# A change to a kernel

A Trainium2 kernel in Tile. Each change is traced through the code before it is run; then its result is given, and at the end why.

## The inputs

From the reference program:

~~~python
D_MODEL = 1024
BATCH = 1
SEQ = 1024
DEPTH = 1
CHUNK = 64
D_MIX = D_MODEL
LRU_WIDTH = D_MIX // 4
LRU_HEADS = 4
LRU_HEAD_DIM = LRU_WIDTH // LRU_HEADS
CONV_WIDTH = 4
LRU_C = 8.0
FOX_WIDTH = D_MIX // 2
FOX_HEAD_DIM = 64
FOX_HEADS = FOX_WIDTH // FOX_HEAD_DIM
Q_BLOCK = 128
RWKV_WIDTH = D_MIX - LRU_WIDTH - FOX_WIDTH
RWKV_HEAD_DIM = 64
RWKV_HEADS = RWKV_WIDTH // RWKV_HEAD_DIM
DECAY_RANK = 32
AAA_RANK = 32
GATE_RANK = 64
N_GROUPS = 4
EXPERTS_PER_GROUP = 4
N_EXPERTS = N_GROUPS * EXPERTS_PER_GROUP
TOP_K = 2
D_EXPERT = 256
NORM_EPS = 1e-6
GN_EPS = 64e-5
LRU_COLS = 2 * LRU_WIDTH
FOX_COLS = 3 * FOX_WIDTH + FOX_HEADS
RWKV_COLS = 3 * RWKV_WIDTH + DECAY_RANK + AAA_RANK + GATE_RANK
D_IN = LRU_COLS + FOX_COLS + RWKV_COLS
kernel_name = 'hybrid_rglru_fox_rwkv7_hiermoe'
~~~

The reference program's inputs, by name, type and shape:

~~~text
x: float32 [1, 1024, 1024]
norm1_g: float32 [1, 1024]
w_in: float32 [1, 1024, 2952]
conv_w: float32 [1, 4, 256]
conv_b: float32 [1, 256]
lru_wa: float32 [1, 4, 64, 64]
lru_ba: float32 [1, 256]
lru_wx: float32 [1, 4, 64, 64]
lru_bx: float32 [1, 256]
lru_lambda: float32 [1, 256]
lru_norm_g: float32 [1, 256]
fox_fb: float32 [1, 8]
fox_qnorm_g: float32 [1, 64]
fox_knorm_g: float32 [1, 64]
fox_norm_g: float32 [1, 512]
rwkv_mu: float32 [1, 896]
rwkv_w0: float32 [1, 256]
rwkv_w2: float32 [1, 32, 256]
rwkv_a0: float32 [1, 256]
rwkv_a2: float32 [1, 32, 256]
rwkv_g2: float32 [1, 64, 256]
rwkv_kk: float32 [1, 256]
rwkv_ka: float32 [1, 256]
rwkv_rk: float32 [1, 4, 64]
rwkv_ln_g: float32 [1, 256]
rwkv_ln_b: float32 [1, 256]
w_out: float32 [1, 1024, 1024]
norm2_g: float32 [1, 1024]
router_gw: float32 [1, 1024, 4]
router_gb: float32 [1, 4]
router_ew: float32 [1, 1024, 16]
router_eb: float32 [1, 16]
exp_w_gate: float32 [1, 16, 1024, 256]
exp_w_up: float32 [1, 16, 1024, 256]
exp_w_down: float32 [1, 16, 256, 1024]
~~~

## The kernel

This version passes the check below. Parts that the changes do not touch are left out, as marked.

~~~python
import math
from contextlib import ExitStack
import numpy as np
import concourse.bass as bass
import concourse.tile as tile
from concourse import mybir
from concourse._compat import with_exitstack
F32 = mybir.dt.float32
F16 = mybir.dt.float16
BF16 = mybir.dt.bfloat16
I32 = mybir.dt.int32
AF = mybir.ActivationFunctionType
ALU = mybir.AluOpType
AX = mybir.AxisListType
PSUM = bass.MemoryType.PSUM
DRAM = bass.MemoryType.DRAM
IOA = bass.IndirectOffsetOnAxis
P = 128
S = 1024
D = 1024
NT = S // P
NK = D // P
CH = 64
NCH = S // CH
NE = 16
CAP = 192
EPS = 1e-6
GN_EPS = 64e-5
EXPW = math.exp(-0.5)
WS = 256.0
LS = 64.0
NQ = 7
W3 = 1.6
W2 = 1.0
FMC = (((7, 0),), ((7, 1),), ((6, 0),), ((6, 1), (0, 0)), ((5, 0),), ((5, 1), (1, 0)), ((4, 0),), ((4, 1), (2, 0)), ((3, 0),))
FMT = ((2,), (4,), (0, 5), (0, 2, 7), (1, 3, 5, 7), (0, 1, 3, 5, 6))
NPS = ()
FSM = False
WC = 0.75
WT = (31.0, 28.0)
FX = (11.0, 0.5, 1e9)
W0 = 2.0
W1 = 3.0
PSPL = True
PLO = True
HPO = 3000
NEW = 6
MTI = 2
SQV = (1, 3, 5, 7)
HFO = (0,)
MK = (4, 7)
WEX = {0: 0}
LOP = 0
NEST = 5
NES2 = 0
GOE = 4
PWX = ((0, 1), (1, 1), (1, 2))
PF = 3
GB = 3
OB = 4
TSC = {0: (4, 5), 2: (6, 7), 4: (8, 9), 6: (10, 11), 8: (12, 13), 10: (14, 15)}
OSC = 4.0
OLG = 2
FST = 0
LST = 1
WU0 = 12
WU1 = 0
WU2 = 0
RHP = 200
RPT = ((0, 5), (5, 7), (7, 8))
LGB = 1
OFP = (4, 12, 20)
OF2 = (14, 20, 24)
OHP = 200
OHP2 = 60
PSH = 12.0 * math.log(2.0)
PV = {}
_c = 0
for _n, _w in (("mu", 7), ("w0", 2), ("a0", 2), ("kk", 2), ("ka", 2), ("rk", 2), ("lng", 2), ("lnb", 2),
               ("cw", 8), ("cb", 2), ("ba", 2), ("bx", 2), ("lam", 2), ("lg", 2), ("fg", 4), ("g1", 8)):
    PV[_n] = _c
    _c += _w
NPV = _c
BR = {}
_c = 0
for _n, _w in (("g2", 1024), ("fb", 8), ("qn", 64), ("kn", 64), ("gb", 4), ("eb", 16)):
    BR[_n] = (_c, _c + _w)
    _c += _w
NBR = _c
CF = {}
_c = 0
for _n, _w in (("id", 128), ("m0", 192), ("m1", 192), ("tri", 128), ("ones", 128), ("tin", 512),
               ("hb", 128), ("b2", 2), ("si", 64), ("tokid", 8),
               ("trash", 2), ("half", 1), ("lim", 8), ("mq", 128), ("mk", 128), ("iota", 256)):
    CF[_n] = (_c, _c + _w)
    _c += _w
NCF = _c
NC0 = CF["mq"][0]
@with_exitstack
def hybrid_layer(ctx: ExitStack, tc: tile.TileContext, d, out, dbg=None, stop=99):
    nc = tc.nc
    V, A, G, PE = nc.vector, nc.scalar, nc.gpsimd, nc.tensor
    cnt = [0]
    def T(pool, shape, dt, tag, bufs=None):
        cnt[0] += 1
        kw = {} if bufs is None else {"bufs": bufs}
        return pool.tile(shape, dt, tag=tag, name=f"{tag}_{cnt[0]}", **kw)
    def pool(name, side=None, bufs=1, **kw):
        return tc.tile_pool(name=name, bufs=bufs, side=side, reuse_waits="tile", **kw)
    def dump(name, ap):
        if dbg is not None and name in dbg:
            nc.sync.dma_start(dbg[name], ap)
    cms = {}
    def opn(name, side=None):
        cms[name] = pool(name, side)
        return cms[name].__enter__()
    def cls(*names):
        for n in names:
            cms.pop(n).__exit__(None, None, None)
    def opnp(name, side=None):
        cms[name] = tc.tile_pool(name=name, bufs=1, space=PSUM, reuse_waits="tile", side=side)
        return cms[name].__enter__()
    pc = ctx.enter_context(pool("pc"))
    py = opn("py")
    psA = opnp("psA", "right")
    psH = opnp("psH")
    pd = ctx.enter_context(tc.tile_pool(name="pd", bufs=1, space=DRAM))
    pbn = [0]
    def PB():
        return T(psA, [P, 512], F32, "pb", bufs=4)
    def PB2():
        return [PB(), PB()]
    HS = (slice(0, 512), slice(512, 1024))
    wz = T(pc, [P, 512], F16, "wz")
    G.memset(wz, 0.0)
    def warm(ps, n):
        for _ in range(n):
            PE.matmul(ps[:, 0:512], wz[:, 0:P], wz, start=True, stop=True)
# ... lines 139 to 148 left out
    def wload(src):
        st = T(pw, [P, NK, P], F32, "wst", bufs=3)
        nc.sync.dma_start(st, src)
        return st
# ... lines 153 to 164 left out
    def C(n):
        return cf[:, CF[n][0]:CF[n][1]]
    def vec(n, i=0):
        return pv[:, PV[n] + i:PV[n] + i + 1]
# ... lines 169 to 171 left out
    def B(n):
        return brow[:, BR[n][0] - 1024:BR[n][1] - 1024]
    lrf = T(px, [P, 3, 256], F32, "lrf")
    nc.sync.dma_start(lrf, d["lrw"])
    lrw = T(pc, [P, 4, 256], F16, "lrw")
    A.activation(lrw[:, 0:3], lrf, AF.Copy, scale=WS)
    V.scalar_tensor_tensor(lrw[32:64, 0:2], lrf[32:64, 0:2], WS, lrw[32:64, 0:2], op0=ALU.mult, op1=ALU.subtract)
    V.scalar_tensor_tensor(lrw[64:128, 3], lrf[64:128, 2], WS, lrw[64:128, 2], op0=ALU.mult, op1=ALU.subtract)
# ... lines 180 to 207 left out
    yT = [None] * NK
    def split(src, hi, lo, scale=1.0, pool=False):
        if pool:
            G.tensor_scalar(src, src, scale, None, op0=ALU.mult)
            A.copy(hi, src)
            G.tensor_tensor(lo, src, hi, op=ALU.subtract)
        else:
            A.activation(hi, src, AF.Copy, scale=scale)
            V.scalar_tensor_tensor(lo, src, scale, hi, op0=ALU.mult, op1=ALU.subtract)
    def inv_sqrt(dst, src, scale, bias, tmp):
        A.activation(tmp, src, AF.Sqrt, scale=scale, bias=bias)
        V.reciprocal(dst, tmp)
    def softplus(dst, u, n, pl, pin=False):
        au = T(pl, [P, n], F32, "sp_a")
        V.tensor_scalar(au, u, -1.0, None, op0=ALU.mult)
        V.tensor_tensor(au, au, u, op=ALU.max)
# ... lines 224 to 228 left out
        V.tensor_scalar(den, e, 2.0, None, op0=ALU.add)
        V.reciprocal(den, den)
        z = T(pl, [P, n], F32, "sp_z")
        V.tensor_tensor(z, e, den, op=ALU.mult)
        z2 = T(pl, [P, n], F32, "sp_z2")
        V.tensor_tensor(z2, z, z, op=ALU.mult)
# ... lines 235 to 239 left out
        V.tensor_tensor(acc, acc, z, op=ALU.mult)
        V.tensor_scalar(den, u, 0.0, None, op0=ALU.max)
        V.tensor_tensor(dst, den, acc, op=ALU.add)
# ... lines 243 to 268 left out
                V.scalar_tensor_tensor(hT[q // 2][:, 1, k, tl], ps[:, j * 256:(j + 1) * 256], vec("g1", k),
                                       hT[q // 2][:, 0, k, tl], op0=ALU.mult, op1=ALU.subtract)
# ... lines 271 to 279 left out
    V.tensor_scalar(p8, spl, 8.0, None, op0=ALU.mult)
# ... lines 281 to 283 left out
        st = wsts.pop(i) if i in wsts else wload(d["wt"][i])
# ... lines 285 to 297 left out
    def shifted(ps, i, dst):
        for hf in range(2):
            A.activation(dst[:, HS[hf]], ps[hf], AF.Copy, scale=omu[:, i:i + 1])
        for lo, hi, src in ((1, 512, ps[0][:, 0:511]), (512, 513, ps[0][:, 511:512]), (513, S, ps[1][:, 0:511])):
            V.scalar_tensor_tensor(dst[:, lo:hi], src, mu2[:, i:i + 1], dst[:, lo:hi], op0=ALU.mult, op1=ALU.add)
    pr = opn("pr", "right")
    def RA():
        return T(psR, [P, 1024], F32, "ra", bufs=1)
    def RB():
        return T(psR, [P, 512], F32, "rb", bufs=2)
    def Q(shape=None, dt=F32, bufs=NQ):
        return T(pr, shape or [P, S], dt, "q4", bufs=bufs)
# ... lines 310 to 314 left out
    def mm2(ps, lhsT, rhs_t, lo, hi):
        for hf in range(2):
            PE.matmul(ps[hf] if isinstance(ps, list) else ps[:, HS[hf]], lhsT, rhs_t[lo:hi, HS[hf]], start=True, stop=True)
    def c3(ap):
        return ap.rearrange("p (c t) -> p c t", c=NCH)
    def low_rank():
        ps = yield from inproj_T(0)
        lr = Q()
        shifted(ps, 0, lr)
        A.activation(lr[0:32], lr[0:32], AF.Tanh)
        A.activation(lr[64:128], lr[64:128], AF.Sigmoid)
        for j, (a, b, c) in enumerate(((0, 32, 64), (32, 64, 64), (64, 128, 0))):
            A.activation(ls[a:b, j], lr[a:b], AF.Copy, scale=LS)
            V.scalar_tensor_tensor(ls[c:c + b - a, j], lr[a:b], LS, ls[a:b, j], op0=ALU.mult, op1=ALU.subtract)
        V.tensor_copy(ls[32:64, 0], ls[0:32, 0])
        V.tensor_copy(ls[0:32, 1], ls[32:64, 1])
    def in_k(ct, res, mids={}):
        kt_ = T(pr, [P, S], F32, "kraw")
        ps = yield from inproj_T(1 + 3 * ct, mids)
        shifted(ps, 1 + 3 * ct, kt_)
        res[ct] = [kt_, None, None]
    def in_r(ct, res, mids={}):
        rt_ = T(pr, [P, S], F32, "rraw")
        ps = yield from inproj_T(2 + 3 * ct, mids)
        shifted(ps, 2 + 3 * ct, rt_)
        res[ct][1] = rt_
    def in_v(ct, res, mids={}):
        vt_ = T(pr, [P, CH + S], F32, "vt")
        G.memset(vt_[:, 0:CH], 0.0)
        ps = yield from inproj_T(3 + 3 * ct, mids)
        shifted(ps, 3 + 3 * ct, vt_[:, CH:])
        res[ct][2] = vt_
    def rwkv(ct, res):
        cs = slice(ct * P, (ct + 1) * P)
        kt_ = res[0]
        kk = Q()
        A.activation(kk, kt_, AF.Copy, scale=vec("kk", ct))
# ... lines 352 to 366 left out
        A.activation(sg, ps, AF.Sigmoid, bias=vec("w0", ct), scale=1.0 / (LS * WS))
# ... lines 368 to 372 left out
        at = Q()
        A.activation(at, ps, AF.Sigmoid, bias=vec("a0", ct), scale=1.0 / (LS * WS))
        gin = sg
        A.activation(gin, cum, AF.Exp, scale=-EXPW)
# ... lines 377 to 379 left out
        A.activation(ginv, cum, AF.Exp, scale=EXPW)
# ... lines 381 to 384 left out
        V.tensor_tensor(kk, kk, ps, op=ALU.mult)
# ... lines 386 to 389 left out
        V.tensor_tensor(kk, kk, at, op=ALU.mult)
        for i in range(2):
            V.tensor_tensor(bk[i][:, :, 0, :], c3(kk)[:, 8 * i:8 * i + 8], c3(ginv)[:, 8 * i:8 * i + 8], op=ALU.mult)
        A.activation(at, at, AF.Identity, scale=vec("ka", ct), bias=oka[:, ct:ct + 1])
        V.tensor_tensor(kt_, kt_, at, op=ALU.mult)
# ... lines 395 to 473 left out
        on = uv
# ... lines 475 to 477 left out
        st = T(pr, [P, 3, NCH], F32, "gnst")
# ... lines 479 to 494 left out
        def out4(g):
            for c in range(4 * g, 4 * g + 4):
                PE.matmul(yps[:, c * CH:(c + 1) * CH], on[c // 8][:, c % 8].rearrange("p h v -> p (h v)"), C("si"),
                          start=True, stop=True)
# ... lines 499 to 539 left out
        V.tensor_tensor(yr, yr, bv, op=ALU.add)
# ... lines 541 to 548 left out
    NL = 6
    def L():
        return T(pa4, [P, S], F32, "a4", bufs=NL)
    xcs, gis, rs_, ges, hss = {}, {}, {}, {}, {}
    def lru_x(ct):
        ps = yield from inproj_T(7 + ct)
        raw = rs_[ct] = L()
        for hf in range(2):
            A.copy(raw[:, HS[hf]], ps[hf])
        xc = xcs[ct] = L()
        A.activation(xc, raw, AF.Identity, scale=cws[:, 6 + ct:7 + ct], bias=vec("cb", ct))
        for j in range(3):
            sh = 3 - j
            V.scalar_tensor_tensor(xc[:, sh:], raw[:, 0:S - sh], cws[:, 2 * j + ct:2 * j + ct + 1], xc[:, sh:],
                                   op0=ALU.mult, op1=ALU.add)
    def gate_a(ct):
        ps = PB2()
        mm2(ps, wab[:, ct], xcs[ct], 0, P)
        for hf in range(2):
            A.activation(rs_[ct][:, HS[hf]], ps[hf], AF.Sigmoid, bias=vec("ba", ct))
        yield 1.7
    def gate_b(ct):
        ps = PB2()
        mm2(ps, wxb[:, ct], xcs[ct], 0, P)
        gi = gis[ct] = L()
        for hf in range(2):
            A.activation(gi[:, HS[hf]], ps[hf], AF.Sigmoid, bias=vec("bx", ct))
        lru_scan(ct)
        yield 1.7
    def lru_scan(ct):
        xc, r, gi = xcs[ct], rs_[ct], gis[ct]
        V.tensor_tensor(gi, gi, xc, op=ALU.mult)
        tau = xc
        A.activation(tau, r, AF.Tanh, scale=p8[:, ct:ct + 1])
        A.activation(r, r, AF.Exp, scale=m8[:, ct:ct + 1])
        a2 = L()
        A.activation(a2, r, AF.Square)
        V.scalar_tensor_tensor(tau, a2, 1.0, tau, op0=ALU.add, op1=ALU.mult)
        A.activation(tau, tau, AF.Sqrt)
        V.tensor_tensor(gi, gi, tau, op=ALU.mult)
        hss[ct] = a2
        V.tensor_tensor_scan(a2, r, gi, 0.0, op0=ALU.mult, op1=ALU.add)
    def lru_out(ct):
        ps = yield from inproj_T(9 + ct)
        r = rs_[ct]
        for hf in range(2):
            A.activation(r[:, HS[hf]], ps[hf], AF.Gelu_apprx_tanh, scale=1.0 / WS)
        V.tensor_tensor(hss[ct], hss[ct], r, op=ALU.mult)
# ... lines 597 to 599 left out
    def lru_norm():
        sqs = []
        for ct in range(2):
            sq = L()
            A.activation(sq, hss[ct], AF.Square)
            sqs.append(sq)
        G.tensor_tensor(sqs[0], sqs[0], sqs[1], op=ALU.add)
        yield 0.01
        lst["sqs"] = sqs
    def lru_norm1():
        sqs = lst["sqs"]
        pn = PB()
        for t in range(NT):
            PE.matmul(pn[:, t:t + 1], sqs[0][:, t * P:(t + 1) * P], C("ones")[:, 0:1], start=True, stop=True)
        inv_sqrt(lrs, pn[:, 0:NT], 1.0 / 256, epsb[:, 0:1], ltm)
        rb = sqs[0]
        A.copy(rb.rearrange("p (t c) -> p t c", t=NT), lrs.unsqueeze(2).to_broadcast([P, NT, P]))
        yield 2.0
    def lru_norm2():
        rb = lst["sqs"][0]
        for hf in range(2):
# ... lines 621 to 637 left out
    V.tensor_scalar(gqk, gqk, 0.125, None, op0=ALU.mult)
# ... lines 639 to 722 left out
        V.tensor_scalar(bia, ncq, PSH, None, op0=ALU.add)
# ... lines 724 to 728 left out
    def forget3():
        cst = fst["cst"]
        pst = PB().bitcast(F16)[:, 0:S]
        for t in range(NT):
            PE.transpose(pst[0:16, t * P:(t + 1) * P], cst[:, t].rearrange("p h r -> p (h r)"), id16)
        crow = T(pa4, [16, S], F16, "crow")
        V.tensor_copy(crow, pst[0:16, :])
        nc.sync.dma_start(crd, crow)
        yield 0.5
    ins, nxt = {}, {}
    wo = [None] * 4
    def wload_o(i):
        w = wo[i] = T(pw, [P, 2, 2, D], F16, "w16", bufs=2)
        for j in range(2):
            st = T(pw, [P, D], F32, "wst", bufs=3)
            nc.sync.dma_start(st, d["wo"][i][:, j])
            split(st, w[:, 0, j], w[:, 1, j], WS)
    mxs = {}
    def fload0():
        qk = fst["qk"] = T(pa4, [P, 2, S], F16, "a4", bufs=NL)
        mxs[0] = T(pa4, [P, 2, NT], F32, "mx0")
        nc.sync.dma_start(qk[:, 0], qd[:, 0, :], transpose=True)
        nc.sync.dma_start(qk[:, 1], kd.rearrange("s h c -> s (h c)")[:, 64:192], transpose=True)
        nc.sync.dma_start(qk[64:68, 0], d["qr"][0])
        nc.sync.dma_start(qk[64:66, 1], crd[0:2, :])
        nc.sync.dma_start(qk[66:68, 1], d["qr"][1, 2:4])
        yield 0.01
    def fmax0(*cs):
        q0, k0 = fst["qk"][:, 0], fst["qk"][:, 1]
        ps, o = PB(), 0
# ... lines 759 to 768 left out
    def wo_first():
        wload_o(0)
        yield 0.01
# ... lines 772 to 799 left out
        def dfill(t):
            while t > 0:
                c = next(dn, None)
                if c is None:
                    return
                t -= c
# ... lines 806 to 819 left out
    def FB(tag, dt=F32, bufs=1):
        t = T(psF if tag in ("s", "ob") else psM, [P, 512], F32, tag, bufs=bufs)
        return t if dt == F32 else t.bitcast(dt)
    KPL = (0, 2, 4, 6, 8, 10)
    KHV = (3, 7)
    KHP = ()
    MAXO = (0, 1, 2, 3, 4, 5, 6, 7)
    MXO, SHA, SHB, PRI = -2, 7, 9, 2
    LAG, FST = 3, 1
    FIL = (2, 2, 2, 2, 2, 2, 2, 2, 2, 2, 2, 2)
    NSB, NM, NO, NOP = 2, 2, 2, 2
    ops_, obs, pvs = {}, {}, {}
    def vload(i, j):
        nc.sync.dma_start(vst[i][j].rearrange("p t h c -> p t (h c)"),
                            vd[512 * i:512 * i + 512, 4 * j:4 * j + 4].rearrange("(t p) h c -> p t (h c)", p=P))
    def fox_pre(h, first=False):
        q3, k1, k2, ql, kh = (T(pf, [P, S], F16, n, bufs=b) for n, b in (("q3", 3), ("k1", 3), ("k2", 2), ("ql", 2), ("kh", 3)))
        sm = nc.scalar if first and FSM else nc.sync
# ... lines 838 to 851 left out
    def fox_max(h, qt, tag="m", nb=NM):
        q3, k1 = ops_[h][0:2]
        n = (qt + 1) * P
        for i, s0 in enumerate(range(0, n, 512)):
            s1 = min(n, s0 + 512)
            sp = FB(tag, bufs=nb)[:, 0:s1 - s0]
            PE.matmul(sp, q3[0:68, qt * P:(qt + 1) * P], k1[0:68, s0:s1], start=True, stop=(s1 < n))
            if s1 == n:
                PE.matmul(sp[:, s1 - s0 - P:s1 - s0], idb, mqb, start=False, stop=True)
            V.tensor_reduce(mxs[h][:, i, qt:qt + 1], sp, axis=AX.X, op=ALU.max)
    def fox_shift(h, tag="m", nb=NM):
        mx = mxs[h][:, 0]
        V.tensor_tensor(mx[:, 4:8], mx[:, 4:8], mxs[h][:, 1, 4:8], op=ALU.max)
        mst = T(pf, [P, NT, 4], F16, "mst", bufs=2)
        G.memset(mst[:, :, 0:2], 64.0)
        V.tensor_scalar(mst[:, :, 2], mx, -1.0 / 64, None, op0=ALU.mult)
        V.scalar_tensor_tensor(mst[:, :, 3], mx, -1.0 / 64, mst[:, :, 2], op0=ALU.mult, op1=ALU.subtract)
        yield
        ps = FB(tag, F16, bufs=nb)
        for t in range(NT):
            PE.transpose(ps[64:68, t * P:(t + 1) * P], mst[:, t], id16)
        A.copy(ops_[h][0][64:68, :], ps[64:68, :])
    SEGS = [(0, kt) for kt in range(4)] + [(1, kt) for kt in range(NT)]
    def fox_av(h, seg):
        i, kt = SEGS[seg]
        q3, _, k2, ql, kh = ops_[h]
# ... lines 878 to 881 left out
        sp = FB("s", bufs=NSB)[:, 0:n]
# ... lines 883 to 887 left out
        A.activation(pfx, sp, AF.Exp, bias=bia[:, kt, h:h + 1])
# ... lines 889 to 897 left out
        (G if seg in KPL else V).tensor_tensor(ptl, pfx, pth, op=ALU.subtract)
# ... lines 899 to 958 left out
        for _ in fox_shift(0, "s", NSB):
# ... lines 960 to 967 left out
    psM = opnp("psM", "right")
    def rnorm(tq, h):
        if h < 7:
            return
        ts = slice(4 * tq, 4 * tq + 4)
        V.tensor_reduce(orr[:, 0, ts], oss[:, ts], axis=AX.X, op=ALU.add)
        inv_sqrt(orr[:, 2, ts], orr[:, 0, ts], 1.0 / 512, epsb[:, 0:1], orr[:, 1, ts])
        V.tensor_scalar(orr[:, 2, ts], orr[:, 2, ts], 1.0 / (WS * OSC), None, op0=ALU.mult)
    def otrans(c, tq):
        ps = FB("op", bufs=NOP)
        for ti in range(4):
            PE.transpose(ps[:, ti * P:(ti + 1) * P], oal[tq][:, ti, c * P:(c + 1) * P], ident)
        qs = slice(tq * 512, (tq + 1) * 512)
        A.activation(yT[2 + c][:, 0, qs], ps, AF.Copy, scale=fg4[:, c:c + 1])
        V.scalar_tensor_tensor(yT[2 + c][:, 1, qs], ps, fg4[:, c:c + 1], yT[2 + c][:, 0, qs], op0=ALU.mult, op1=ALU.subtract)
    TRS = {}
# ... lines 984 to 991 left out
        def at(u, f):
            sched.setdefault(max(u, 0), []).append(f)
# ... lines 994 to 1020 left out
        for _ in fill:
# ... lines 1022 to 1027 left out
    def PO(tag, dt=F32, bufs=2):
        t = T(psO, [P, 512], F32, tag, bufs=bufs)
        return t if dt == F32 else t.bitcast(dt)
    pk = opn("pk", "right")
    pe = opn("pe", "right")
    pt = opn("pt")
    wx = {}
# ... lines 1035 to 1037 left out
    G.memset(wsb, WS)
    def wexp(e, pool_=False):
        r = wx.setdefault(e, [])
        for i in range(len(r), 3):
            n = (3 * e + i - NEW) % (NEST + NES2)
            if 3 * e + i >= NEW and n >= NEST:
                st = T(pms[0], [P, 2048], F32, "est2", bufs=NES2)
                if ges[0] < NES2:
                    ges[0] += 1
                    G.tensor_copy(st[:, 0:1], ges[1])
            else:
                st = T(pe, [P, 2048], F32, "est", bufs=NEST)
            src = d["wgu"][e, i].rearrange("p k c -> p (k c)") if i < 2 else d["wdn"][e].rearrange("p k c -> p (k c)")
            nc.sync.dma_start(st, src)
            w = T(pe, [P, 2, 2048], F16, "e16", bufs=NEW)
            sc = WS if e < GOE else go
            if (e, i) in PWX:
                G.tensor_tensor(st, st, wsb.to_broadcast([P, 2048]), op=ALU.mult)
                G.tensor_copy(w[:, 0], st)
                G.tensor_tensor(w[:, 1], st, w[:, 0], op=ALU.subtract)
            else:
                A.activation(w[:, 0], st, AF.Copy, scale=sc)
                V.scalar_tensor_tensor(w[:, 1], st, sc, w[:, 0], op0=ALU.mult, op1=ALU.subtract)
            r.append(w)
# ... lines 1062 to 1075 left out
    nc.sync.dma_start(out[S:S + P, :], zt)
    nc.sync.dma_start(out[S + P:S + CAP, :], zt[0:CAP - P])
    td = T(pd, [S, 2 * D], F16, "td")
    lg = T(pk, [P, NT, 20], F32, "lg")
    def R(*shape):
        cnt[0] += 1
        return pt.tile([P] + list(shape), F32, tag=f"r{cnt[0]}", name=f"r{cnt[0]}")
    cmps = {}
    for n in {b - a for a, b in RPT}:
        cmps[n] = R(5 * n, 16)
        G.memset(cmps[n], 0.0)
    M16 = T(pk, [P, NE, NT], F16, "M16")
    posm = T(pk, [P, NE, NT], F32, "posm")
    oh0 = T(pk, [P, NT, 256], F16, "oh0")
    iota16 = T(pk, [P, 256], F16, "iota16")
    G.tensor_copy(iota16, sio)
    go = T(pk, [P, 1], F32, "go")
    info = T(pk, [P, NE, NT, 5], F16, "info")
    G.tensor_copy(info[:, :, :, 0], C("tokid").unsqueeze(1).to_broadcast([P, NE, NT]))
    G.memset(info[:, :, :, 1], 1.0)
    s2 = T(pt, [P, 4, NT], F32, "s2")
    HF = [slice(0, 512), slice(512, 1024)]
    tws = {}
    def out_tile(t, fill):
        qs = slice(t * P, (t + 1) * P)
        if t in WEX:
            wexp(WEX[t])
# ... lines 1103 to 1105 left out
        for hf in range(2):
            for k in order:
                for yi, wi in ((0, 0), (0, 1), (1, 0)):
                    PE.matmul(ps[:, HF[hf]], yT[k][:, yi, qs], wo[k // 2][:, wi, k % 2, HF[hf]],
                              start=(k == order[0] and yi == 0 and wi == 0), stop=(k == order[-1] and yi == 1))
                    n += 1
                    if n in (OFP if t > OLG else OF2):
# ... lines 1113 to 1118 left out
        for hf in range(2):
# ... lines 1120 to 1122 left out
        def squares():
            sq = T(pw, [P, D], F32, "wst", bufs=3) if t == NT - 1 else tf
            for hf in range(2):
                A.activation(sq[:, HF[hf]], x1[:, HF[hf]], AF.Square, accum_out=s2[:, hf, t:t + 1])
                if hf == 0:
                    V.tensor_scalar(s2[:, 2, t:t + 1], s2[:, 0, t:t + 1], 1.0 / D, EPS, op0=ALU.mult, op1=ALU.add)
            inv_sqrt(s2[:, 3, t:t + 1], s2[:, 1, t:t + 1], 1.0 / D, s2[:, 2, t:t + 1], s2[:, 0, t:t + 1])
# ... lines 1130 to 1137 left out
        if t == NT - 1:
            V.tensor_scalar(s2[:, 0, t:t + 1], s2[:, 3, t:t + 1], 1.0 / WS, None, op0=ALU.mult)
            t16 = T(pw, [P, 2, 2, D], F16, "w16", bufs=2)[:, 0]
            A.activation(tf, tf, AF.Copy, scale=s2[:, 3, t:t + 1])
            A.copy(t16[:, 0], tf)
            for hf in range(2):
# ... lines 1144 to 1149 left out
        for hf in range(2):
# ... lines 1151 to 1155 left out
    def logits(t):
        t16 = tws.pop(t)
        tT = T(pw, [P, 2, NK, P], F16, "wst", bufs=3)
        for hf in range(2):
# ... lines 1160 to 1169 left out
        ps = PO("lg", bufs=LGB)
        for k in range(NK):
            for hi in range(2):
                PE.matmul(ps[:, 0:40 - 20 * hi], tT[:, hi, k], wr16[:, k, 0:2 - hi].rearrange("p s c -> p (s c)"),
                          start=(k == 0 and hi == 0), stop=(k == NK - 1 and hi == 1))
        sc = s2[:, 0, t:t + 1] if t == NT - 1 else 1.0 / WS
        V.scalar_tensor_tensor(lg[:, t], ps[:, 20:40], sc, brow[:, BR["gb"][0] - 1024:BR["eb"][1] - 1024],
                               op0=ALU.mult, op1=ALU.add)
        V.scalar_tensor_tensor(lg[:, t], ps[:, 0:20], sc, lg[:, t], op0=ALU.mult, op1=ALU.add)
        yield
    def onehot(e, oh, tiles):
        for t in tiles:
            V.tensor_scalar(oh[:, t], iota16, posm[:, e, t:t + 1], None, op0=ALU.is_equal)
    def te(ap, t0, t1):
        return ap[:, :, t0:t1].rearrange("p e t -> p t e")
    def select(t0, t1):
        n = t1 - t0
        L = lg[:, t0:t1].rearrange("p t (q e) -> p (t q) e", e=4)
        cm = cmps[n]
        c4 = cm.rearrange("p q (i j) -> p q i j", j=4)
        sh = [P, 5 * n, 2, 2]
        lo, hi, ev, od = L[:, :, 0:2], L[:, :, 2:4], L[:, :, 0:4:2], L[:, :, 1:4:2]
        V.tensor_tensor(c4[:, :, 2:4, 0:2], lo.unsqueeze(2).to_broadcast(sh), hi.unsqueeze(3).to_broadcast(sh),
                        op=ALU.is_ge)
        V.tensor_tensor(c4[:, :, 0:2, 2:4], hi.unsqueeze(2).to_broadcast(sh), lo.unsqueeze(3).to_broadcast(sh),
                        op=ALU.is_gt)
        V.tensor_tensor(cm[:, :, 4:15:10], ev, od, op=ALU.is_ge)
        V.tensor_tensor(cm[:, :, 1:12:10], od, ev, op=ALU.is_gt)
        rk = R(n, 5, 4)
        V.tensor_reduce(rk.rearrange("p t q e -> p (t q) e"), c4, axis=AX.X, op=ALU.add)
        sel = R(n, 4)
        V.tensor_scalar(sel, rk[:, :, 0], 0.0, None, op0=ALU.is_equal)
        V.scalar_tensor_tensor(te(M16, t0, t1).rearrange("p t (g e) -> p t g e", e=4), rk[:, :, 1:5], 2.0,
                               sel.unsqueeze(3).to_broadcast([P, n, 4, 4]), op0=ALU.is_lt, op1=ALU.mult)
    def prefix(ps, t, own=True):
        for x in range(t):
            PE.matmul(ps[:, t * NE:(t + 1) * NE], one16, M16[:, :, x], start=(x == 0), stop=False)
        if own:
            PE.matmul(ps[:, t * NE:(t + 1) * NE], tri16, M16[:, :, t], start=(t == 0), stop=True)
    def K(*shape):
        cnt[0] += 1
        return T(pk, [P] + list(shape), F32, f"k{cnt[0]}")
    mx = K(NT, 5)
    ex = K(NT, 20)
    def shifted_logits(t0, t1):
        L = lg[:, t0:t1].rearrange("p t (q e) -> p (t q) e", e=4)
        m = mx[:, t0:t1].rearrange("p t q -> p (t q)")
        V.tensor_reduce(m, L, axis=AX.X, op=ALU.max)
        V.tensor_tensor(ex[:, t0:t1].rearrange("p t (q e) -> p (t q) e", e=4), L,
                        m.unsqueeze(2).to_broadcast([P, 5 * (t1 - t0), 4]), op=ALU.subtract)
    def weights():
        W = K(NT, NE)
        V.tensor_tensor(W, ex[:, :, 4:20], M16.rearrange("p e t -> p t e"), op=ALU.mult)
        sm = K(NT)
        V.tensor_reduce(sm, W, axis=AX.X, op=ALU.add)
        gs = K(NT)
        V.tensor_reduce(gs, ex[:, :, 0:4], axis=AX.X, op=ALU.add)
        V.scalar_tensor_tensor(sm, sm, 1.0 / 4096.0, gs, op0=ALU.mult, op1=ALU.mult)
        V.reciprocal(sm, sm)
        V.tensor_tensor(W, W, sm.unsqueeze(2).to_broadcast([P, NT, NE]), op=ALU.mult)
        i1, i2, i3 = (info[:, :, :, c].rearrange("p e t -> p t e") for c in (2, 3, 4))
        V.tensor_copy(i1, W)
        V.tensor_tensor(W, W, i1, op=ALU.subtract)
        V.tensor_copy(i2, W)
        V.tensor_tensor(i3, W, i2, op=ALU.subtract)
    def table_mm(e, j, oh, ps, c0=0, c1=5):
        for b in range(2):
            for t in range(NT):
                PE.matmul(ps[:, (2 * j + b) * 5 + c0:(2 * j + b) * 5 + c1], oh[:, t, b * P:(b + 1) * P],
                          info[:, e, t, c0:c1], start=(t == 0), stop=(t == NT - 1))
    def table_idx(ps, n):
        tab = T(pk, [P, 8, 2], F32, "tab", bufs=2)
        tb = tab[:, 0:2 * n]
        V.tensor_copy(tb, ps[:, 0:10 * n].rearrange("p (n c) -> p n c", c=5)[:, :, 0:2])
        gi = T(pk, [P, 8], I32, "gi", bufs=3)
        V.tensor_copy(gi[:, 0:2 * n], tb[:, :, 0])
        sf = T(pk, [P, 8], F32, "sf", bufs=2)
        s_ = sf[:, 0:2 * n]
        V.tensor_scalar(s_, tb[:, :, 1], -1.0, 1.0, op0=ALU.mult, op1=ALU.add)
        s3 = s_.rearrange("p (n b) -> p n b", b=2)
        V.tensor_tensor(s3, s3, C("trash").unsqueeze(1).to_broadcast([P, n, 2]), op=ALU.mult)
        V.tensor_tensor(s_, s_, tb[:, :, 0], op=ALU.add)
        V.tensor_scalar(s3[:, :, 1], s3[:, :, 1], 2.0, C("half"), op0=ALU.mult, op1=ALU.add)
        si = T(pk, [P, 8], I32, "si", bufs=3)
        V.tensor_copy(si[:, 0:2 * n], s_)
        ges[1] = s_[:, 0:1]
        return gi, si
    def table_w(ps, n):
        tb = ps[:, 0:10 * n].rearrange("p (n c) -> p n c", c=5)
        ww = T(pk, [P, 8], F32, "ww", bufs=3)
        w_ = ww[:, 0:2 * n]
        V.tensor_reduce(w_, tb[:, :, 2:5], axis=AX.X, op=ALU.add)
        V.tensor_scalar(w_, w_, 1.0 / (4096.0 * WS), None, op0=ALU.mult)
        return ww
    N7 = NT - 1
    with tc.manual_schedule(engines={mybir.EngineType.PE}):
        for t in range(NT):
            out_tile(t, logits(t - OLG) if t >= OLG else iter(()))
        for t in range(NT - OLG, NT):
            with tc.high_priority(offset=OHP2):
                for _ in logits(t):
                    pass
        for r in RPT[:-1]:
            select(*r)
            pp = PO("tr", bufs=4 - LGB)
            for t in range(*r):
                prefix(pp, t)
            V.tensor_tensor(te(posm, *r), pp[:, r[0] * NE:r[1] * NE].rearrange("p (t e) -> p t e", e=NE), te(M16, *r),
                            op=ALU.mult)
        p7 = PO("tr", bufs=4 - LGB)
        prefix(p7, N7, False)
        with tc.high_priority(offset=RHP):
            select(N7, NT)
            PE.matmul(p7[:, N7 * NE:NT * NE], tri16, M16[:, :, N7], start=False, stop=True)
            V.tensor_tensor(posm[:, :, N7], p7[:, N7 * NE:NT * NE], M16[:, :, N7], op=ALU.mult)
        onehot(0, oh0, range(N7))
        with tc.high_priority(offset=RHP):
# ... lines 1287 to 1295 left out
        for x in range(NT):
            PE.matmul(pt_[:, 0:NE], one16, M16[:, :, x], start=(x == 0), stop=(x == N7))
    V.tensor_scalar(go, posm[:, 0, N7:NT], 0.0, WS, op0=ALU.mult, op1=ALU.add)
    nmx = T(pk, [P, 1], F32, "nmx")
    V.tensor_reduce(nmx, pt_[:, 0:NE], axis=AX.X, op=ALU.max)
    rds = T(pk, [P, 8], F32, "rds")
    V.tensor_tensor(rds, nmx.to_broadcast([P, 8]), C("lim"), op=ALU.is_gt)
    nr = T(pk, [P, 1], F32, "nr")
    V.tensor_reduce(nr, rds, axis=AX.X, op=ALU.add)
    nri = T(pk, [P, 1], I32, "nri")
    V.tensor_copy(nri, nr)
    dump("posm", posm)
    cls("psO", "psA", "pt", "po", "pw", "py")
    psM = opnp("psM")
    def PM(tag, n=512, dt=F32, bufs=1):
        t = T(psM, [P, n], F32, tag, bufs=bufs)
        return t if dt == F32 else t.bitcast(dt)
    pm = opn("pm")
    pm2 = opn("pm2")
    pms.append(pm2)
    pm3 = opn("pm3")
    out2 = out.rearrange("r (h c) -> (r h) c", h=2)
    def gather(e, j, tab):
        gi = tab[1]
        g1 = T(pm, [P, 2 * D], F16, "g1", bufs=GB)
        G.indirect_dma_start(g1, None, td, IOA(ap=gi[:, 2 * j:2 * j + 1], axis=0), bounds_check=S - 1)
        g2 = T(pm, [64, 2 * D], F16, "g2", bufs=GB)
        G.indirect_dma_start(g2, None, td, IOA(ap=gi[0:64, 2 * j + 1:2 * j + 2], axis=0), bounds_check=S - 1)
        return g1, g2
    def transp(tg, g1, g2):
        for i in range(2):
            for q in range(2):
                ps = PM("tr", 512, F16, 2)
                for kk_ in range(4):
                    k = 4 * q + kk_
                    PE.transpose(ps[:, kk_ * CAP:kk_ * CAP + P], g1[:, i * D + k * P:i * D + (k + 1) * P], id16)
                    PE.transpose(ps[:, kk_ * CAP + P:(kk_ + 1) * CAP], g2[:, i * D + k * P:i * D + (k + 1) * P],
                                 id16[0:64, 0:64])
                dst = tg[:, i, 4 * q:4 * q + 4].rearrange("p k c -> p (k c)")
                if q == 0:
                    A.copy(dst, ps[:, 0:4 * CAP])
                else:
                    V.tensor_copy(dst, ps[:, 0:4 * CAP])
                yield
    def gate_up(w, tg, fill, last=False):
        pg = [PM("pg", bufs=2), PM("pg", bufs=2)]
        sg = T(pm3, [P, 2 * CAP], F32, "sg", bufs=2)
        hd = T(pm3, [P, 2, 2, CAP], F16, "hd", bufs=2)
        hdf = hd.rearrange("p s f c -> p s (f c)")
        def hidden(c):
            A.activation(sg[:, c], pg[0][:, c], AF.Silu, scale=1.0 / WS)
            V.scalar_tensor_tensor(sg[:, c], pg[1][:, c], 1.0 / WS, sg[:, c], op0=ALU.mult, op1=ALU.mult)
            A.copy(hdf[:, 0, c], sg[:, c])
            V.tensor_tensor(hdf[:, 1, c], sg[:, c], hdf[:, 0, c], op=ALU.subtract)
        for gu, f in ((0, 0), (1, 0), (0, 1), (1, 1)) if last else ((0, 0), (0, 1), (1, 0), (1, 1)):
            c0 = gu * 256 + f * P
            cs = slice(f * CAP, (f + 1) * CAP)
            for k in range(NK):
                wk = w[k // 4].rearrange("p s (k c) -> p s k c", k=4)
                for wi, hi in ((0, 0), (0, 1), (1, 0)):
                    PE.matmul(pg[gu][:, cs], wk[:, wi, k % 4, c0:c0 + P], tg[:, hi, k],
                              start=(k == 0 and wi == 0 and hi == 0), stop=(k == NK - 1 and wi == 1))
            next(fill, None)
            if last and gu == 1:
                hidden(cs)
        if not last:
            hidden(slice(0, 2 * CAP))
        return hd
    def down(w, hd, j, tab):
        ww, gi, si = tab
        wd = w[2].rearrange("p s (f c) -> p s f c", f=2)
        pa_ = PM("pa", 1024)
        pb_ = PM("pb")
        for f in range(2):
            for hi, wi in ((0, 0), (0, 1), (1, 0)):
                st, sp = (f == 0 and hi == 0 and wi == 0), (f == 1 and hi == 1)
                for hf in range(2):
                    PE.matmul(pa_[:, hf * 512:(hf + 1) * 512], hd[:, hi, f, 0:P], wd[:, wi, f, hf * 512:(hf + 1) * 512],
                              start=st, stop=sp)
        for f in range(2):
            for hi, wi in ((0, 0), (0, 1), (1, 0)):
                st, sp = (f == 0 and hi == 0 and wi == 0), (f == 1 and hi == 1)
                for hf in range(2):
                    PE.matmul(pb_[64 * hf:64 * hf + 64, :], hd[:, hi, f, P:CAP], wd[:, wi, f, hf * 512:(hf + 1) * 512],
                              start=st, stop=sp)
        ya = T(pm, [P, D], F32, "ya", bufs=2)
        A.activation(ya, pa_, AF.Copy, scale=ww[:, 2 * j:2 * j + 1])
        yb = T(pm, [P, 512], F32, "yb", bufs=2)
        V.tensor_scalar(yb, pb_, ww[:, 2 * j + 1:2 * j + 2], None, op0=ALU.mult)
        G.indirect_dma_start(out, IOA(ap=si[:, 2 * j:2 * j + 1], axis=0), ya, None, compute_op=ALU.add,
                             bounds_check=S + CAP - 1)
        G.indirect_dma_start(out2, IOA(ap=si[:, 2 * j + 1:2 * j + 2], axis=0), yb, None, compute_op=ALU.add,
                             bounds_check=2 * (S + CAP) - 1)
    TABS = ((4, 2), (6, 2), (8, 2), (10, 2), (12, 2), (14, 2))
    def moe_pass(idx, wfn):
        with tc.manual_schedule(engines={mybir.EngineType.PE}):
            tabs, gs, hds, ohs, pss = {}, {}, {}, {}, {}
            grp = {e0 + j: (e0, j, n) for e0, n in TABS for j in range(n)}
            def oh_(x):
                if x < NE and x not in ohs:
                    ohs[x] = T(pm3, [P, NT, 256], F16, "oh", bufs=OB)
                    onehot(x, ohs[x], range(NT))
            def tm_(x):
                if x >= NE:
                    return
                e0, j, n = grp[x]
                if j == 0:
                    pss[e0] = PM("tb")
                table_mm(x, j, ohs[x], pss[e0])
                if j == n - 1:
                    tb = (table_w(pss[e0], n), *table_idx(pss[e0], n))
                    for i in range(n):
                        tabs[e0 + i] = (i, tb)
            def gath(e):
                if e < NE:
                    gs[e] = gather(e, *tabs[e])
            def newtg():
                return T(pm, [P, 2, NK, CAP], F16, "tg", bufs=2)
            if idx is None:
                oh_(0)
            else:
                ohs[0] = oh0
            for x in range(2):
                if x == 1:
                    warm(PM("pb"), WU1)
                if x or idx is None:
                    oh_(x)
                    ps = PM("tb")
                    table_mm(x, 0, ohs[x], ps, 0, 2)
                    idx = table_idx(ps, 1)
                tabs[x] = (0, (None, *idx))
                gath(x)
            wexp(0)
            tg = newtg()
            warm(PM("pb"), WU2)
            for _ in transp(tg, *gs[0]):
                pass
            for x in (2, 3):
                oh_(x)
            wfn()
            def first(rest):
                for _ in range(FST):
                    next(rest)
                    yield
                ps = PM("tb")
                for x in range(2):
                    table_mm(2 + x, x, ohs[2 + x], ps, 0, 2)
                idx = table_idx(ps, 2)
                for x in range(2):
                    tabs[2 + x] = (x, (None, *idx))
                gath(2)
                gath(3)
                yield from rest
            def later(e, rest):
                if TSC.get(e - 1, ()):
                    for _ in range(LST):
                        next(rest, None)
                        yield
                for x in TSC.get(e - 1, ()):
                    tm_(x)
                gath(e + 3)
                yield from rest
            for e in range(NE + 1):
                for x in range(e + 1, min(e + PF, NE - 1) + 1):
                    wexp(x)
                fill, nt = iter(()), None
                if e + 1 < NE:
                    nt = newtg()
                    fill = transp(nt, *gs[e + 1])
                    fill = later(e, fill) if e else first(fill)
                if e == NE - 1:
                    down(wx.pop(e - 1), hds[e - 1], *tabs[e - 1])
                if e < NE:
                    hds[e] = gate_up(wx[e], tg, fill, e == NE - 1)
                if e == 0:
                    ps = PM("tb")
                    for x in range(4):
                        table_mm(x, x, ohs[x], ps, 2, 5)
                    ww = table_w(ps, 4)
                    for x in range(4):
                        j, t_ = tabs[x]
                        tabs[x] = (j, (ww[:, 2 * (x - j):2 * (x - j) + 4], *t_[1:]))
                for x in TSC.get(e, ()):
                    oh_(x)
                if e >= 1 and e != NE - 1:
                    down(wx.pop(e - 1), hds[e - 1], *tabs[e - 1])
                tg = nt
    moe_pass(idx0, weights)
    rounds = nc.values_load(nri[0:1, 0:1], min_val=0, max_val=8)
    with tc.For_i(0, rounds, 1):
        V.tensor_scalar(posm, posm, -float(CAP), None, op0=ALU.add)
        moe_pass(None, lambda: None)
    cls("psM", "pm3", "pm2", "pm", "pe", "pk")
def _const():
    i = np.arange(P)
    j = np.arange(CH)
    c = np.zeros((P, NCF), np.float32)
    def put(n, a):
        c[:, CF[n][0]:CF[n][1]] = a
    put("id", np.eye(P))
    jj = i % CH
    strict = (jj[:, None] < j[None, :]).astype(np.float32)
    incl = (jj[:, None] <= j[None, :]).astype(np.float32)
    one = np.ones((P, CH), np.float32)
    put("m0", np.concatenate([strict, one, incl], 1))
    put("m1", np.concatenate([strict, incl, one], 1))
    put("tri", (i[:, None] <= i[None, :]))
    put("ones", 1.0)
    tin = np.zeros((P, 16, 32), np.float32)
    for q in range(2):
        for m in range(16):
            tin[64 * q:64 * q + 64, m, 2 * m + q] = 1.0
    put("tin", tin.reshape(P, 512))
    put("hb", (i[:, None] // CH == i[None, :] // CH))
    put("b2", (i[:, None] // CH == np.arange(2)[None, :]))
    put("si", (jj[:, None] == j[None, :]))
    put("iota", (np.r_[np.arange(CAP), np.arange(P, CAP)] + 1)[None, :])
    put("mq", np.where(i[None, :] <= i[:, None], 0.0, -1e30))
    put("mk", np.where(i[:, None] <= i[None, :], 0.0, -1e30))
    put("tokid", np.arange(NT)[None, :] * P + i[:, None])
    put("trash", np.stack([S + i, S + P + i % CH], 1))
    put("half", (i // CH)[:, None])
    put("lim", np.array([CAP * (r + 1) if CAP * (r + 1) < S else 2 * S for r in range(8)])[None, :])
    return c
def _pack(inp):
# ... lines 1521 to 1530 left out
    def kp(m):
        return m.reshape(NK, P, -1).transpose(1, 0, 2)
# ... lines 1533 to 1538 left out
    gu = np.concatenate([a["exp_w_gate"][0], a["exp_w_up"][0]], -1)
    o["wgu"] = f(gu.reshape(NE, 2, 4, P, 512).transpose(0, 1, 3, 2, 4))
    o["wdn"] = f(a["exp_w_down"][0].reshape(NE, 2, P, D).transpose(0, 2, 1, 3))
    pv = np.zeros((P, NPV), np.float32)
    def put(n, v):
        v = v.reshape(-1, P).T
        pv[:, PV[n]:PV[n] + v.shape[1]] = v
    mu = a["rwkv_mu"][0]
    put("mu", np.concatenate([mu[c - p0] for c in cols[:7]]))
    for n, k in (("w0", "rwkv_w0"), ("a0", "rwkv_a0"), ("kk", "rwkv_kk"), ("ka", "rwkv_ka"), ("rk", "rwkv_rk"),
                 ("lng", "rwkv_ln_g"), ("lnb", "rwkv_ln_b"), ("cw", "conv_w"), ("cb", "conv_b"), ("ba", "lru_ba"),
                 ("bx", "lru_bx"), ("lam", "lru_lambda"), ("lg", "lru_norm_g"), ("fg", "fox_norm_g"), ("g1", "norm1_g")):
        put(n, a[k][0])
    o["pv"] = pv
    o["br"] = f(np.concatenate([a[k][0].reshape(-1) for k in
# ... lines 1554 to 1556 left out
    for j, (k, n) in enumerate((("rwkv_w2", 3), ("rwkv_a2", 3), ("rwkv_g2", 2))):
        lrw[0:n * a[k][0].shape[0], j] = np.tile(a[k][0], (n, 1))
    o["lrw"] = lrw
    def bd(m):
        r = np.zeros((P, 2, P), np.float32)
        for h in range(4):
            q = 64 * (h % 2)
            r[q:q + 64, h // 2, q:q + 64] = m[h]
        return r
# ... lines 1566 to 1574 left out
_OUT = ((S + CAP, D), "float32")
def kernel(**inputs):
    import concourse.bacc as _bacc
    from concourse.bass_utils import run_bass_kernel_spmd as _run
    nc = _bacc.Bacc("TRN2", target_bir_lowering=False, num_devices=1)
    arrays, d = {}, {}
    for name, a in _pack(inputs).items():
        arrays[f"in_{name}_dram"] = a
        d[name] = nc.dram_tensor(f"in_{name}_dram", a.shape, mybir.dt.from_np(a.dtype), kind="ExternalInput").ap()
    out = nc.dram_tensor("out_0_dram", _OUT[0], mybir.dt.from_np(np.dtype(_OUT[1])), kind="ExternalOutput").ap()
# ... lines 1585 to 1589 left out
~~~

## The check

Each version is built for the chip and then run in the instruction-level simulator with its race detector on. The run must end, and the outputs must be finite and agree with the reference within bounds. A version can fail by a data race, a semaphore race, a deadlock, NaN or inf, wrong values, a read of memory that it has not written, or a refusal by the build. The simulator fills memory that was never written with NaN and refuses most reads of bytes that still belong to an earlier tile. Tile gives a tile its slot at its first write; tiles of one tag take their slots in the order in which the code first writes them, while other ready work may be reordered; a deadlock over slots is found when the kernel is built. The race detector takes semaphore waits and drains, with what follows from them, as order. Queue order serves between TensorE's matmuls and transposes, except in the row-tile case below; on another engine it does not order a compute instruction's write after an earlier compute instruction's read, whatever the distance. It also counts as data races, when nothing orders them, two engines on one PSUM bank and 32-partition quadrant, reads included; two matmuls from different row tiles of one tiling mode into one bank and quadrant; and two Pool instructions in which different Q7 cores both read or both write the same 16 partitions, the cores being counted from each operand's start partition. A wait on an engine's compute instruction covers its earlier compute instructions. Most reads of SBUF or PSUM bytes last written under another tensor's name are refused, padding included.

## Change 1, to the kernel above

~~~diff
--- before.py
+++ after.py
@@ -58,11 +58,12 @@
 PF = 3
 GB = 3
 OB = 4
-TSC = {0: (4, 5), 2: (6, 7), 4: (8, 9), 6: (10, 11), 8: (12, 13), 10: (14, 15)}
+TSC = {i: (i + 4,) for i in range(12)}
+OHB = 1
 OSC = 4.0
 OLG = 2
 FST = 0
-LST = 1
+LST = 2
 WU0 = 12
 WU1 = 0
 WU2 = 0
@@ -1386,7 +1387,7 @@
                              bounds_check=S + CAP - 1)
         G.indirect_dma_start(out2, IOA(ap=si[:, 2 * j + 1:2 * j + 2], axis=0), yb, None, compute_op=ALU.add,
                              bounds_check=2 * (S + CAP) - 1)
-    TABS = ((4, 2), (6, 2), (8, 2), (10, 2), (12, 2), (14, 2))
+    TABS = tuple((i, 1) for i in range(4, 16))
     def moe_pass(idx, wfn):
         with tc.manual_schedule(engines={mybir.EngineType.PE}):
             tabs, gs, hds, ohs, pss = {}, {}, {}, {}, {}
@@ -1466,6 +1467,9 @@
                 if e == NE - 1:
                     down(wx.pop(e - 1), hds[e - 1], *tabs[e - 1])
                 if e < NE:
+                    if OHB == 0:
+                        for x in TSC.get(e, ()):
+                            oh_(x)
                     hds[e] = gate_up(wx[e], tg, fill, e == NE - 1)
                 if e == 0:
                     ps = PM("tb")
@@ -1475,10 +1479,14 @@
                     for x in range(4):
                         j, t_ = tabs[x]
                         tabs[x] = (j, (ww[:, 2 * (x - j):2 * (x - j) + 4], *t_[1:]))
-                for x in TSC.get(e, ()):
-                    oh_(x)
+                if OHB == 1:
+                    for x in TSC.get(e, ()):
+                        oh_(x)
                 if e >= 1 and e != NE - 1:
                     down(wx.pop(e - 1), hds[e - 1], *tabs[e - 1])
+                if OHB == 2:
+                    for x in TSC.get(e, ()):
+                        oh_(x)
                 tg = nt
     moe_pass(idx0, weights)
     rounds = nc.values_load(nri[0:1, 0:1], min_val=0, max_val=8)
~~~

### Trace

1. The diff, hunk by hunk.
   - `TSC` becomes `{0: (4,), 1: (5,), ..., 11: (15,)}`, one expert per trip instead of two every second trip. A new global `OHB = 1` is added.
   - `LST` goes from 1 to 2, the number of `transp` pieces that `later` emits before its table work.
   - `TABS` becomes twelve groups `(4,1)..(15,1)`. It drives tags `tb` (PSUM, one bank), `tab`, `gi`, `sf`, `si` and `ww`.
   - A block before `gate_up` runs only for `OHB == 0`, so it is dead.
   - The old `oh_` loop is now under `OHB == 1`, at the same place, and is live. It touches tag `oh`.
   - A block after `down` runs only for `OHB == 2`, so it is dead.

2. Names and `LST`. `OHB` and `TSC` are module names, and no printed line inside `hybrid_layer` rebinds them. `FST` is rebound locally by `LAG, FST = 3, 1`, which the diff does not affect. `gate_up` calls `next(fill, None)` four times. With `LST = 2`, call 1 emits transpose piece 1, call 2 piece 2, call 3 runs `tm_`, then `gath(e + 3)`, then piece 3, and call 4 emits piece 4. All four pieces of `tg` get written, so no part of it is left unwritten for the next expert.

3. Are tables and gathers present in time?
   - At e=1, `TSC.get(0)` is (4,), so `tm_(4)` sets `tabs[4]` and `gath(4)` follows.
   - At e=2, `tm_(5)` precedes `gath(5)`. At e=12, `tm_(15)` precedes `gath(15)`. At e=13 `TSC.get(12)` is empty, and `gath(16)` is cut by `e < NE`.
   - `gs[e+1]`, taken when `transp` is called, was set at trip e-2 for e of at least 3. For e=1 and e=2, `gs[2]` and `gs[3]` come from `first`.
   
   No `KeyError` arises.

4. Tag `oh`, `bufs=OB` = 4. In the first pass expert 0 uses `oh0`, and experts 1, 2, 3 take three slots. `oh_(4)` after `gate_up(0)` takes the fourth. `oh_(5)` at e=1 takes the slot of expert 1, whose last read is `table_mm(x, x, ohs[x], ps, 2, 5)` at e=0, earlier on PE. In the loop pass 0 to 3 fill all four, and `oh_(4)` follows that same e=0 read. Later each `oh_(e+4)` takes the slot of expert e, read by `tm_(e)` long before. This tag has room.

5. Columns for a group of one. `j` is 0, so `table_mm` writes `ps[:, 0:5]` and `ps[:, 5:10]`, and both `table_w(ps, 1)` and `table_idx(ps, 1)` read `0:10`. `tabs[x] = (0, tb)`, so `down` reads `ww[:, 0:1]` and `ww[:, 1:2]`, both written. The group for b=1 starts after the group for b=0 has stopped. The Trainium skill's PSUM page says a start clears written-bits and not data, so the finished columns survive.

6. Slots of the table tags are now consumed twice as fast. `tab` and `sf` have 2, `gi`, `si` and `ww` have 3, and `tb` has 1 by the default of `PM`. The values in `tab` and `sf` die inside `table_idx`, apart from `sf` waiting on the `si` copy. `gi` dies at the gather: `gi(4)` takes the slot of `gi(0)`, `gi(5)` that of `gi(1)`, `gi(6)` that of `gi(2,3)`, all gathered earlier. `si` and `ww` live until `down`, so they need running by hand.

7. `si` order: 0, 1, (2,3), 4, 5, 6. The 0 tile comes from lines left out, but `idx0` is a `table_idx` result by its use in `tabs`.
   - `si(4)` at e=1 takes the slot of `si(0)`, read by `down` of expert 0, which is emitted after `gate_up` at e=1. The copy waits, but it does not hold `tb`: the PSUM reads are the `tab` copy and the reduce in `table_w`. PE continues to that `down`.
   - `si(5)` likewise waits for expert 1's `down` at e=2.
   
   No cycle appears through `si` alone so far.

8. `ww` order: the first is the four-expert tile from `ww = table_w(ps, 4)` at e=0. Earlier calls pass `None` in that place. Then comes `ww(4)` at e=1 in the second slot and `ww(5)` at e=2 in the third. At e=3, `TSC.get(2)` is (6,), so `tm_(6)` calls `table_w` and `ww(6)` is the fourth tile for three slots. It needs the slot of `ww(0..3)`. Who reads that last? `tabs[3]` keeps `ww[:, 4:8]`, read in `down` for expert 3 by `A.activation(ya, pa_, AF.Copy, scale=ww[:, 2 * j:2 * j + 1])` and `V.tensor_scalar(yb, pb_, ww[:, 2 * j + 1:2 * j + 2], ...)`. That `down` is emitted at e=4, since trip e calls `down` with e-1, and it comes after `gate_up(wx[4], ...)`.

9. Does the wait close into a ring? At e=3, `V.tensor_reduce(w_, tb[:, :, 2:5], ...)` is both the first write of `ww(6)` and a read of `tb(6)`. It cannot run before expert 3's `down`, so `tb(6)` stays held. At e=4, call 3 of `next(fill, None)` inside `gate_up` runs `tm_(7)`: `pss[7] = PM("tb")`, then `table_mm(7, 0, ...)`, whose first matmul writes the single `tb` slot. It waits for the release of `tb(6)`, hence for the reduce of `table_w(6)`. The matmuls of `down` for expert 3 come later in PE code order, and `with tc.manual_schedule(engines={mybir.EngineType.PE})` encloses the pass, so they are not moved ahead. The ring is:
   - `table_mm(7)` waits for the reduce of `table_w(6)` through `tb`;
   - that reduce waits for expert 3's `ya` and `yb` reads through `ww`;
   - those wait for expert 3's `pa_` and `pb_` matmuls;
   - those stand behind `table_mm(7)` on PE.

10. Could reordering on Vector break it? Moving `table_idx(6)` ahead lets `gi(6)` and the gather proceed, but the reduce itself is what lacks its slot. Tiles of one tag are first written in code order, so `ww(7)` cannot help. In the old grouping `ww` ran (0..3), (4,5), (6,7), (8,9). The fourth came at e=5, after expert 3's `down` at e=4, so three slots were enough. The one-expert grouping removes that margin.

11. Remaining places. The two dead `OHB` blocks emit nothing. `LST = 2` does not alter the ring, because every call inside `gate_up(4)` precedes the `down`. The added `table_w` and `table_idx` instructions use the same operands and engines at width 2, all legal. The lines left out do not bear on this ring.

12. Weighing. The slot ring over `ww` and `tb` follows from printed lines alone, holds under the fixed PE order, and appears in the first pass at e=4. No race, stale read or wrong value was found that would be met earlier. The forecast is a deadlock over slots, most likely reported when the kernel is built.

Verdict before the run: it deadlocks (chance of passing: 4 in 100).

### Result

The version deadlocked.

~~~text
DeadlockException: Deadlock detected!
Tile ww_1409_9023 (needed by I-9024, InstTensorReduce from kernel.py::1262) is waiting for a slot of tag 'ww' of pool 'pk' (bufs=3); all of that tag's slots are held by ww_1337_8394, ww_1353_8535, ww_1381_8779.
Tile oh_1530_10069 (needed by I-10070, InstTensorScalarPtr from kernel.py::1183) is waiting for a slot of tag 'oh' of pool 'pm3' (bufs=4); all of that tag's slots are held by oh_1418_9093, oh_1446_9337, oh_1474_9581, oh_1502_9825.
Tile e16_1372_8662 (needed by I-8663, InstActivation from kernel.py::1060) is waiting for a slot of tag 'e16' of pool 'pe' (bufs=6); all of that tag's slots are held by e16_1317_8121, e16_1340_8408, e16_1342_8413, e16_1344_8418, e16_1368_8652, e16_1370_8657.
Tile tb_1436_9250 (needed by I-9251, InstMatmult from kernel.py::1239) is waiting for a slot of tag 'tb' of pool 'psM' (bufs=1); all of that tag's slots are held by tb_1408_9006.
Tile est_1425_9143 (needed by I-9144, InstDMACopy from kernel.py::1052) is waiting for a slot of tag 'est' of pool 'pe' (bufs=5); all of that tag's slots are held by est_1371_8660, est_1395_8894, est_1397_8899, est_1399_8904, est_1423_9138.
If the tiles on a line above must be live at the same time, raise bufs= for their tag or give some of them another tag.
  line 1593, in kernel: with tile.TileContext(nc) as tc:
~~~

## Trying a fix

Steps 8 and 9 found this ring. Tile `ww_1409_9023`, wanted by I-9024, is their `ww(6)`. Its holders 1337, 1353 and 1381 are `ww(0..3)`, `ww(4)` and `ww(5)`. `tb_1436_9250` waits on `tb_1408_9006`. `ww` needs a fourth slot.

~~~diff
--- before.py
+++ after.py
@@ -1258,5 +1258,5 @@
     def table_w(ps, n):
         tb = ps[:, 0:10 * n].rearrange("p (n c) -> p n c", c=5)
-        ww = T(pk, [P, 8], F32, "ww", bufs=3)
+        ww = T(pk, [P, 8], F32, "ww", bufs=4)
         w_ = ww[:, 0:2 * n]
         V.tensor_reduce(w_, tb[:, :, 2:5], axis=AX.X, op=ALU.add)
~~~

With four slots `ww(6)` writes at once and frees `tb`. From `ww(7)` on, each reduce waits for the `down` at the end of its own trip, before the next `table_mm`. `si` keeps three slots: its copy waits without holding `tb`, and two `sf` slots cover that lag. The cost is 32 bytes a partition, and the space total rests partly on left-out lines. Those lines and a hidden second fault remain the risk, both small. Chance of passing: 87 in 100.

The patched version passed the check.

The run confirms that a fourth `ww` slot is enough, and that three `si` slots and the space suffice; it was not made on a chip. The patch cures the fault for the check. It gives up no line of the change, only 32 bytes a partition. The loop pass calls the same `table_w`, so it needs no mend of its own. `LST = 2` and the one-expert groups passed together.

## Why change 1 failed

The deciding rule is Tile's slot rule, joined to the PE order that `manual_schedule` keeps: an instruction that waits for a slot must not keep occupied another tag's slot, here the only one of `tb`, which PE needs before it reaches the reader that frees the first slot. The code gives the order and the message bears it out. Before the change, pairs protected these lines: the fourth `ww` tile came at e=5, after the `down` that frees the oldest. The `oh`, `e16` and `est` lines are likely consequences; the patch left those tags alone and the run passed.

On a chip. The build stops while the instructions are being ordered, so no program exists and nothing reaches a chip.

The trace in hindsight. The trace's forecast was right, for the right cause. Steps 8 and 9 decided it, and both hold.

Two statements elsewhere are false, without effect. Step 4 says that the slot which each later `oh_(e+4)` takes was read by `tm_(e)`. Experts 2 and 3 have no `tm_` call; their last read is `table_mm(x, x, ohs[x], ps, 2, 5)` at e=0, as for expert 1, so the tag still has room. Step 5 says that both helpers "read `0:10`". For a group of one, `table_idx` reads columns 0, 1, 5 and 6, and `table_w` reads 2 to 4 and 7 to 9; only the sliced view spans ten columns.

Step 7 rested on `idx0` from lines left out, which the ring does not need. Its `si` waits hold no `tb` bank, and the patched version passed with three `si` slots. Step 10's doubt, whether reordering on Vector breaks the ring, is settled by the build's refusal.

To carry over. When a grouping of table tiles is made finer, recount for each tag how many tiles are made before the last reader of the oldest, and check whether the instruction waiting for a slot also keeps occupied a slot of another tag, with no other slot free, that the fixed PE order needs before that reader.
